# A change to a kernel

A Trainium2 kernel in Tile for eight cores. Each change is traced through the code before it is run; then its result is given, and at the end why.

## The inputs

From the reference program:

~~~python
D_MODEL = 1024
BATCH = 1
SEQ = 256
DEPTH = 2
GRID_W = 64
CTX_LEN = 256
RET_HEADS = 4
RET_QK_HEAD = 128
RET_V_HEAD = 256
RET_QK_WIDTH = RET_HEADS * RET_QK_HEAD
RET_V_WIDTH = RET_HEADS * RET_V_HEAD
CONV_WIDTH = 1024
CONV_TAPS = 3
D_FF = 2816
CHUNK = 128
N_MOD = 9
ROPE_BASE = 10000.0
NORM_EPS = 1e-6
IN_SECTIONS = (RET_QK_WIDTH, RET_V_WIDTH, RET_QK_WIDTH, RET_V_WIDTH, CONV_WIDTH, CONV_WIDTH, CONV_WIDTH, D_MODEL, D_MODEL)
IN_WIDTH = 2 * RET_QK_WIDTH + 2 * RET_V_WIDTH + 3 * CONV_WIDTH + 2 * D_MODEL
KV_WIDTH = RET_QK_WIDTH + RET_V_WIDTH
kernel_name = "hybrid_retention_shortconv_macaron_dit"
_drawn_inputs = setup_float32
def setup_float32(seed: int = 0) -> dict:
    key = jax.random.key(0)
    ks = jax.random.split(key, 20)
    def nrm(k, shape, scale=1.0):
        return jax.random.normal(k, shape, jnp.float32) * scale
    base_decay = jnp.log1p(-jnp.power(2.0, -5.0 - jnp.arange(RET_HEADS, dtype=jnp.float32)))
    return {
        "x": nrm(ks[0], (BATCH, SEQ, D_MODEL)),
        "c": nrm(ks[1], (BATCH, D_MODEL)),
        "ctx": nrm(ks[2], (BATCH, CTX_LEN, D_MODEL)),
        "c_ctx": nrm(ks[3], (D_MODEL,)),
        "norm_w": 1.0 + nrm(ks[4], (DEPTH, 3, D_MODEL), 0.05),
        "w_mod": nrm(ks[5], (DEPTH, D_MODEL, N_MOD * D_MODEL), 0.3 * D_MODEL ** -0.5),
        "b_mod": nrm(ks[6], (DEPTH, N_MOD * D_MODEL), 0.02),
        "ffn1_w_up": nrm(ks[7], (DEPTH, D_MODEL, 2 * D_FF), D_MODEL ** -0.5),
        "ffn1_w_down": nrm(ks[8], (DEPTH, D_FF, D_MODEL), D_FF ** -0.5),
        "w_in": nrm(ks[9], (DEPTH, D_MODEL, IN_WIDTH), D_MODEL ** -0.5),
        "ret_log_decay": base_decay[None, None, :] * (1.0 + nrm(ks[10], (DEPTH, 2, RET_HEADS), 0.05)),
        "conv_w": nrm(ks[11], (DEPTH, CONV_TAPS, CONV_WIDTH), CONV_TAPS ** -0.5),
        "w_ret_out": nrm(ks[12], (DEPTH, RET_V_WIDTH, D_MODEL), RET_V_WIDTH ** -0.5),
        "w_conv_out": nrm(ks[13], (DEPTH, CONV_WIDTH, D_MODEL), CONV_WIDTH ** -0.5),
        "w_out": nrm(ks[14], (DEPTH, D_MODEL, D_MODEL), D_MODEL ** -0.5),
        "ffn2_w_up": nrm(ks[15], (DEPTH, D_MODEL, 2 * D_FF), D_MODEL ** -0.5),
        "ffn2_w_down": nrm(ks[16], (DEPTH, D_FF, D_MODEL), D_FF ** -0.5),
        "final_norm_w": 1.0 + nrm(ks[17], (D_MODEL,), 0.05),
    }
def setup_float32(seed=0):
    import zlib
    import numpy as np
    out = dict(_drawn_inputs(seed))
    spreads = {}
    factors = {'c_ctx': 3.007, 'norm_w': 2.982}
    for name, (base, spread) in spreads.items():
        noise = np.random.default_rng([zlib.crc32(name.encode()), seed]).standard_normal(out[name].shape)
        drawn = base * np.exp(spread * noise) if base else spread * noise
        out[name] = __import__('jax').numpy.asarray(drawn.astype(out[name].dtype))
    for name, factor in factors.items():
        out[name] = (out[name] * factor).astype(out[name].dtype)
    return out
def setup_inputs():
    return {k: jnp.asarray(v).astype(jnp.bfloat16) for k, v in setup_float32(0).items()}
~~~

## The kernel

This version passes the check below. Lines that stand in the diff are not repeated here, as marked.

~~~python
import math
import numpy as np
import concourse.bass as bass
from concourse import mybir
from concourse.kernels.custom_comms import mesh
BF = mybir.dt.bfloat16
F32 = mybir.dt.float32
I32 = mybir.dt.int32
ACT = mybir.ActivationFunctionType
OP = mybir.AluOpType
G8 = [list(range(8))]
P, KT, T, TS = 128, 8, 256, 32
# ... lines 13 to 18 stand in the diff
def rope_tables():
    n_freq = 32
    inv = (10000.0 ** (-np.arange(n_freq, dtype=np.float32) / n_freq)).astype(np.float32)
    tok = np.arange(256)
    cos = np.zeros((128, 256), np.float32)
    sin = np.zeros((128, 256), np.float32)
    for blk, pos in ((0, tok // 64), (64, tok % 64)):
        ang = pos[None, :].astype(np.float32) * inv[:, None]
        cos[blk:blk + 32] = np.cos(ang)
        cos[blk + 32:blk + 64] = np.cos(ang)
        sin[blk:blk + 32] = -np.sin(ang)
        sin[blk + 32:blk + 64] = np.sin(ang)
    return cos, sin
def rel_tables():
    j = np.arange(128)[:, None, None]
    rf = np.zeros((2, 128, 4, 128), np.float32)
    rb = np.zeros((2, 128, 4, 128), np.float32)
    mf = np.zeros((2, 128, 4, 128), np.float32)
    mb = np.zeros((2, 128, 4, 128), np.float32)
    for half in range(2):
        i = half * 128 + np.arange(128)[None, None, :]
        jt = np.arange(2)[None, :, None]
        key = jt * 128 + j
        rf[half, :, 0:2] = i + 256 - key
        rb[half, :, 0:2] = 256 - i + key
        mf[half, :, 0:2] = 1.0
        mb[half, :, 0:2] = 1.0
        rf[half, :, 2:4] = np.maximum(i - key, 0)
        rb[half, :, 2:4] = np.maximum(key - i, 0)
        mf[half, :, 2:4] = (i >= key)
        mb[half, :, 2:4] = (key >= i)
    s = 128.0 ** -0.5
    return np.stack([rf, rb], 2).reshape(2, 128, 1024), np.stack([mf * s, mb * s], 2).reshape(2, 128, 1024)
def kernel(tc, ins, outs):
    nc = tc.nc
    out = outs[0]
    cos_np, sin_np = rope_tables()
    rel_np, msk_np = rel_tables()
    cos_d = nc.inline_tensor(cos_np, name="cos_tab")
    sin_d = nc.inline_tensor(sin_np, name="sin_tab")
    rel_d = nc.inline_tensor(rel_np, name="rel_tab")
    msk_d = nc.inline_tensor(msk_np, name="msk_tab")
    import ml_dtypes
    perm = np.zeros((128, 128), np.float32)
    for p in range(128):
        perm[p ^ 32, p] = 1.0
    cst = np.concatenate([np.eye(128, dtype=np.float32), perm], 1).astype(ml_dtypes.bfloat16)
    cst_d = nc.inline_tensor(cst, name="cst_tab")
    import contextlib
    with contextlib.ExitStack() as es:
        wp = es.enter_context(tc.sbuf_pool(name="wp", bufs=1))
# ... lines 70 to 102 stand in the diff
            ld(wmA[:, k:k + 4], wm0[:, k:k + 4, bass.ds(sp_pid * 256, 256)])
        W = {}
        def load_up(l, f):
            wu = wp.tile([128, 2, 8, FF], BF, name="wu", tag="wu", bufs=3)
            src = ins["ffn%d_w_up" % f][l].rearrange("(k p) m -> p k m", p=128)
            for k in range(0, 8, 2):
                for ab in range(2):
                    ld(wu[:, ab, k:k + 2], src[:, k:k + 2, bass.ds(sp_pid * FF + ab * 2816, FF)])
            W["u", l, f] = wu
        def load_down(l, f):
# ... lines 113 to 119 stand in the diff
            wk = wp.tile([128, 8, 128], BF, name="wk", tag="wk", bufs=2)
            wv = wp.tile([128, 8, 256], BF, name="wv", tag="wv", bufs=2)
# ... lines 122 to 184 stand in the diff
            sh = mv[:, base:base + 8, ci]
            sc = mv[:, base + 8:base + 16, ci]
            A = cp.tile([128, 8], F32, name="A_%d%d%s" % (l, i, s))
            w = vec[:, (l * 3 + i) * 8:(l * 3 + i) * 8 + 8]
            nc.vector.scalar_tensor_tensor(A[:], sc, 1.0, w, OP.add, OP.mult)
            AB[l, i, s] = (A, sh)
        GT = {}
        def derive_gate(l, i, s, mv, base):
            ci = 0 if s == "x" else 1
            g = cp.tile([128, 8], F32, name="G_%d%d%s" % (l, i, s))
            nc.vector.tensor_scalar(g[:], mv[:, base:base + 8, ci], 0.5, None, OP.mult)
            GT[l, i, s] = g
        def bc_f(a):
            return a.unsqueeze(2).to_broadcast([128, 8, 32])
        def rsqrt(dst, src, n):
            x = ap.tile([128, 128], F32, name="rqx", tag="rqx", bufs=1)
            nc.vector.tensor_scalar(x[:, 0:n], src, EPS, None, OP.add)
            y = ap.tile([128, 128], F32, name="rqy", tag="rqy", bufs=1)
            nc.vector.tensor_scalar(y[:, 0:n].bitcast(I32), x[:, 0:n].bitcast(I32), -0.5, float(0x5F375A86), OP.mult, OP.add)
            t = ap.tile([128, 128], F32, name="rqt", tag="rqt", bufs=1)
            for it in range(2):
                nc.vector.scalar_tensor_tensor(t[:, 0:n], x[:, 0:n], -0.5, y[:, 0:n], OP.mult, OP.mult)
                nc.vector.tensor_tensor(t[:, 0:n], t[:, 0:n], y[:, 0:n], OP.mult)
                nc.vector.scalar_tensor_tensor(dst if it == 1 else y[:, 0:n], t[:, 0:n], 1.5, y[:, 0:n], OP.add, OP.mult)
# ... lines 209 to 219 stand in the diff
            if B is None:
                nc.vector.tensor_tensor(send, xa[:], rb, OP.mult)
# ... lines 222 to 330 stand in the diff
            nc.vector.memset(u[:, 0:1], 0.0)
            nc.vector.memset(u[:, 257:258], 0.0)
            nc.vector.tensor_tensor(u[:, 1:257], cs[:], psc[:, 256:512], OP.mult)
            cw = [vec[:, 56 + l * 3 + t:57 + l * 3 + t] for t in range(3)]
            cy = ap.tile([128, 256], F32, name="cy", tag="e1", bufs=8)
# ... lines 336 to 474 stand in the diff
~~~

## The check

Each version is built for the chip and then run in the instruction-level simulator with its race detector on. The run must end, and the outputs must be finite and agree with the reference within bounds. A version can fail by a data race, a semaphore race, a deadlock, NaN or inf, wrong values, a read of memory that it has not written, or a refusal by the build. The simulator fills memory that was never written with NaN and refuses most reads of bytes that still belong to an earlier tile. Tile gives a tile its slot at its first write; tiles of one tag take their slots in the order in which the code first writes them, while other ready work may be reordered; a deadlock over slots is found when the kernel is built.

## Change 1, to the kernel above

~~~diff
--- before.py
+++ after.py
@@ -13,6 +13,7 @@
 FF = 352
 EPS = 1e-6
 KSZ = (128, 128, 96)
+K3 = ((0, 3), (3, 6), (6, 8))
 def input_shard_spec():
     ax = ("core_a", "core_b", "hbm")
     return {"x": (None, ax, None), "ctx": (None, ax, None)}
@@ -70,33 +71,38 @@
         cp = es.enter_context(tc.sbuf_pool(name="cp", bufs=1))
         ap = es.enter_context(tc.sbuf_pool(name="ap", bufs=2))
         pA = es.enter_context(tc.psum_pool(name="pA", bufs=5))
-        pB = es.enter_context(tc.psum_pool(name="pB", bufs=3))
+        pB = es.enter_context(tc.psum_pool(name="pB", bufs=2))
+        es.enter_context(tc.manual_schedule(engines={mybir.EngineType.PE, mybir.EngineType.DVE, mybir.EngineType.Activation}))
         sp_pid = nc.sync.partition_id()
         ac_pid = nc.scalar.partition_id()
         dv_pid = nc.vector.partition_id()
+        po_pid = nc.gpsimd.partition_id()
         sp_h = nc.sync.snap(sp_pid // 2)
-        cc = cp.tile([16, 128], BF, name="cc")
+        cc = cp.tile([18, 128], BF, name="cc")
         nc.scalar.dma_start(out=cc[0:8, :], in_=ins["c"][0].rearrange("(k p) -> k p", p=128))
         nc.scalar.dma_start(out=cc[8:16, :], in_=ins["c_ctx"][:].rearrange("(k p) -> k p", p=128))
+        bm = [ins["b_mod"][l].rearrange("(t p) -> t p", p=128) for l in range(2)]
+        nc.scalar.dma_start(out=cc[16:18, :], in_=bm[0][bass.ds(ac_pid * 2, 2), :])
         cst_t = cp.tile([128, 256], BF, name="cst_t")
         nc.scalar.dma_start(out=cst_t[:], in_=cst_d[:, :])
         ident = cst_t[:, 0:128]
         permt = cst_t[:, 128:256]
         xin = {}
-        for s, nm in (("c", "ctx"), ("x", "x")):
-            xin[s] = ap.tile([32, 1024], BF, name="xin_" + s, tag="ds")
+        for s, nm in (("x", "x"), ("c", "ctx")):
+            xin[s] = ap.tile([32, 1024], BF, name="xin_" + s, tag="b4", bufs=8)
             nc.scalar.dma_start(out=xin[s][:], in_=ins[nm][0])
-        st = cp.tile([80, 128], BF, name="st")
-        nc.scalar.dma_start(out=st[0:48, :], in_=ins["norm_w"].rearrange("l i (k p) -> (l i k) p", p=128))
-        bm = [ins["b_mod"][l].rearrange("(t p) -> t p", p=128) for l in range(2)]
-        nc.scalar.dma_start(out=st[62:64, :], in_=bm[0][bass.ds(ac_pid * 2, 2), :])
-        nc.scalar.dma_start(out=st[64:71, :], in_=bm[0][bass.ds(ac_pid * 7 + 16, 7), :])
-        nc.scalar.dma_start(out=st[71:80, :], in_=bm[1][bass.ds(ac_pid * 9, 9), :])
-        nc.scalar.dma_start(out=st[48:56, :], in_=ins["final_norm_w"].rearrange("(k p) -> k p", p=128))
-        nc.scalar.dma_start(out=st[56:62, :], in_=ins["conv_w"].rearrange("l t c -> (l t) c")[:, bass.ds(ac_pid * 128, 128)])
+        st = cp.tile([78, 128], BF, name="st")
+        nc.gpsimd.dma_start(out=st[0:48, :], in_=ins["norm_w"].rearrange("l i (k p) -> (l i k) p", p=128))
+        nc.gpsimd.dma_start(out=st[62:69, :], in_=bm[0][bass.ds(po_pid * 7 + 16, 7), :])
+        nc.gpsimd.dma_start(out=st[69:78, :], in_=bm[1][bass.ds(po_pid * 9, 9), :])
+        nc.gpsimd.dma_start(out=st[48:56, :], in_=ins["final_norm_w"].rearrange("(k p) -> k p", p=128))
+        nc.gpsimd.dma_start(out=st[56:62, :], in_=ins["conv_w"].rearrange("l t c -> (l t) c")[:, bass.ds(po_pid * 128, 128)])
+        warm = cp.tile([128, 8], F32, name="warm")
+        nc.vector.memset(warm[:], 0.0)
+        nc.scalar.activation(warm[:], warm[:], ACT.Silu)
         def ld(dst, src):
             nc.sync.dma_start(out=dst, in_=src)
-        wmA = wp.tile([128, 8, 256], BF, name="wmA")
+        wmA = wp.tile([128, 8, 256], BF, name="wmA", tag="wd", bufs=3)
         wm0 = ins["w_mod"][0].rearrange("(k p) m -> p k m", p=128)
         wm1 = ins["w_mod"][1].rearrange("(k p) m -> p k m", p=128)
         for k in range(0, 8, 4):
@@ -113,7 +119,8 @@
             wd = wp.tile([128, 3, 1024], BF, name="wd", tag="wd", bufs=3)
             src = ins["ffn%d_w_down" % f][l]
             for k in range(3):
-                ld(wd[0:KSZ[k], k], src[bass.ds(sp_pid * FF + k * 128, KSZ[k]), :])
+                for a in (0, 512):
+                    ld(wd[0:KSZ[k], k, a:a + 512], src[bass.ds(sp_pid * FF + k * 128, KSZ[k]), a:a + 512])
             W["d", l, f] = wd
         def load_mix(l):
             src = ins["w_in"][l].rearrange("(k p) m -> p k m", p=128)
@@ -122,63 +129,77 @@
             wq = wp.tile([128, 8, 128], BF, name="wq", tag="wq", bufs=2)
             wg = wp.tile([128, 8, 256], BF, name="wg", tag="wg", bufs=2)
             wc = wp.tile([128, 5, 8, 128], BF, name="wc", tag="wc", bufs=2)
-            for k in range(0, 8, 4):
-                ld(wk[:, k:k + 4], src[:, k:k + 4, bass.ds(sp_h * 128, 128)])
-            for k in range(0, 8, 4):
-                ld(wv[:, k:k + 4], src[:, k:k + 4, bass.ds(sp_h * 256 + 512, 256)])
-            for k in range(0, 8, 4):
-                ld(wq[:, k:k + 4], src[:, k:k + 4, bass.ds(sp_h * 128 + 1536, 128)])
+            for a, b in K3:
+                ld(wk[:, a:b], src[:, a:b, bass.ds(sp_h * 128, 128)])
+            for a, b in K3:
+                ld(wq[:, a:b], src[:, a:b, bass.ds(sp_h * 128 + 1536, 128)])
+            for a, b in K3:
+                ld(wv[:, a:b], src[:, a:b, bass.ds(sp_h * 256 + 512, 256)])
             for c in (1, 2, 0):
-                for k in range(0, 8, 4):
-                    ld(wc[:, c, k:k + 4], src[:, k:k + 4, bass.ds(sp_pid * 128 + 3072 + c * 1024, 128)])
-            for k in range(0, 8, 4):
-                ld(wg[:, k:k + 4], src[:, k:k + 4, bass.ds(sp_h * 256 + 2048, 256)])
+                for a, b in K3:
+                    ld(wc[:, c, a:b], src[:, a:b, bass.ds(sp_pid * 128 + 3072 + c * 1024, 128)])
+            for a, b in K3:
+                ld(wg[:, a:b], src[:, a:b, bass.ds(sp_h * 256 + 2048, 256)])
             for c in (3, 4):
-                for k in range(0, 8, 4):
-                    ld(wc[:, c, k:k + 4], src[:, k:k + 4, bass.ds(sp_pid * 128 + 3072 + c * 1024, 128)])
+                for a, b in K3:
+                    ld(wc[:, c, a:b], src[:, a:b, bass.ds(sp_pid * 128 + 3072 + c * 1024, 128)])
             wro = wp.tile([128, 8, 128], BF, name="wro", tag="wro", bufs=2)
             wco = wp.tile([128, 8, 128], BF, name="wco", tag="wco", bufs=2)
             for t, n in ((wro, "w_ret_out"), (wco, "w_conv_out")):
                 s2 = ins[n][l].rearrange("(k p) m -> p k m", p=128)
-                for k in range(0, 8, 4):
-                    ld(t[:, k:k + 4], s2[:, k:k + 4, bass.ds(sp_pid * 128, 128)])
+                for a, b in K3:
+                    ld(t[:, a:b], s2[:, a:b, bass.ds(sp_pid * 128, 128)])
             wo = wp.tile([128, 1024], BF, name="wo", tag="wo", bufs=2)
-            ld(wo[:], ins["w_out"][l][bass.ds(sp_pid * 128, 128), :])
+            for a in (0, 512):
+                ld(wo[:, a:a + 512], ins["w_out"][l][bass.ds(sp_pid * 128, 128), a:a + 512])
             W["m", l] = (wk, wv, wq, wg, wc, wro, wco, wo)
+        def load_mod(wsrc, n, base):
+            w = wp.tile([128, 8, 1152], BF, name="wmB", tag="wmB", bufs=1)
+            h = n * 64
+            for k in range(8):
+                for a in (0, h):
+                    ld(w[:, k, a:a + h], wsrc[:, k, bass.ds(sp_pid * (2 * h) + (base + a), h)])
+            return w
         load_up(0, 1)
+        wmB = load_mod(wm0, 7, 2048)
         load_down(0, 1)
-        wmB = wp.tile([128, 8, 1152], BF, name="wmB", tag="wmB", bufs=1)
-        for k in range(8):
-            ld(wmB[:, k, 0:896], wm0[:, k, bass.ds(sp_pid * 896 + 2048, 896)])
+        clk = {"t": 0.0}
+        def mm(o, w, m, start, stop, n):
+            nc.tensor.matmul(o, w, m, start=start, stop=stop)
+            clk["t"] += max(n, 64) / 1950.0
+        def acc(o, w, y, n, kk=8):
+            for k in range(kk):
+                mm(o, w(k), y(k), k == 0, k == kk - 1, n)
         ones = cp.tile([128, 128], BF, name="ones")
         nc.vector.memset(ones[:], 1.0 / 1024.0)
         ones2 = cp.tile([128, 128], BF, name="ones2")
         nc.vector.memset(ones2[:], 1.0 / 256.0)
-        pt = pB.tile([128, 16], BF, name="pt", tag="pb")
-        nc.tensor.transpose(pt[:], cc[:], cst_t[0:16, 0:16])
+        pt = pB.tile([128, 18], BF, name="pt", tag="pb")
+        nc.tensor.transpose(pt[:], cc[:], cst_t[0:18, 0:18])
         cT = cp.tile([128, 8, 2], BF, name="cT")
-        nc.scalar.activation(cT[:], pt[:].rearrange("p (c k) -> p k c", c=2), ACT.Silu)
-        pt2 = pB.tile([128, 80], BF, name="pt2", tag="pb")
-        nc.tensor.transpose(pt2[:], st[:], cst_t[0:80, 0:80])
-        vec = cp.tile([128, 80], F32, name="vec")
-        nc.vector.tensor_copy(vec[:], pt2[:])
+        nc.scalar.activation(cT[:], pt[:, 0:16].rearrange("p (c k) -> p k c", c=2), ACT.Silu)
+        vecA = cp.tile([128, 2], F32, name="vecA")
+        nc.vector.tensor_copy(vecA[:], pt[:, 16:18])
         xr = {}
-        for s in ("c", "x"):
+        for s in ("x", "c"):
             px = pB.tile([128, 8, 32], BF, name="px", tag="pb")
             for k in range(8):
                 nc.tensor.transpose(px[:, k, :], xin[s][:, k * 128:(k + 1) * 128], cst_t[0:32, 0:32])
             xr[s] = cp.tile([128, 8, 32], F32, name="xr_" + s)
             nc.vector.tensor_copy(xr[s][:], px[:])
-        def mods(wt, off, n, bcol, name):
-            ps = pB.tile([128, n, 2], F32, name="psmod", tag="pb")
+        def mods(wt, n, bias, name):
+            ps = pB.tile([128, n, 2], F32, name="psmod", tag="pm", bufs=1)
             for t in range(n):
                 for k in range(8):
-                    nc.tensor.matmul(ps[:, t, :], wt[:, k, off + t * 128:off + (t + 1) * 128], cT[:, k, :], start=(k == 0), stop=(k == 7))
+                    mm(ps[:, t, :], wt[:, k, t * 128:(t + 1) * 128], cT[:, k, :], k == 0, k == 7, 2)
+                if t % 3 == 2:
+                    yield 0.0
             sd = cp.tile([128, n * 2], F32, name="sd_" + name)
-            nc.vector.tensor_tensor(sd[:].rearrange("p (t c) -> p t c", c=2), ps[:], vec[:, bcol:bcol + n].unsqueeze(2).to_broadcast([128, n, 2]), OP.add)
+            nc.vector.tensor_tensor(sd[:].rearrange("p (t c) -> p t c", c=2), ps[:], bias.unsqueeze(2).to_broadcast([128, n, 2]), OP.add)
             rv = cp.tile([128, 8, n * 2], F32, name="rv_" + name)
             mesh.tile_mesh_allgather_device(tc, rv[:], sd[:], "R p f -> S p R f", replica_groups=G8, stream="m")
-            return rv[:].rearrange("p r (t c) -> p (r t) c", c=2)
+            MV[name] = rv[:].rearrange("p r (t c) -> p (r t) c", c=2)
+        MV = {}
         AB = {}
         def derive(l, i, s, mv, base):
             ci = 0 if s == "x" else 1
@@ -209,11 +230,12 @@
         def norm_send(s, A, B, send):
             sq = ap.tile([128, 8, 32], BF, name="sq", tag="sq")
             nc.scalar.activation(sq[:], xr[s][:], ACT.Square)
+            xa = ap.tile([128, 8, 32], F32, name="xa", tag="xa_" + s, bufs=1)
+            nc.vector.tensor_tensor(xa[:], xr[s][:], bc_f(A), OP.mult)
+            yield L_SQ
             ps = pB.tile([128, 32], F32, name="psn", tag="pb")
             for k in range(8):
-                nc.tensor.matmul(ps[:], ones[:], sq[:, k, :], start=(k == 0), stop=(k == 7))
-            xa = ap.tile([128, 8, 32], F32, name="xa", tag="e1", bufs=8)
-            nc.vector.tensor_tensor(xa[:], xr[s][:], bc_f(A), OP.mult)
+                mm(ps[:], ones[:], sq[:, k, :], k == 0, k == 7, 32)
             rs = ap.tile([128, 32], F32, name="rs", tag="rs")
             rsqrt(rs[:], ps[:], 32)
             rb = rs[:].unsqueeze(1).to_broadcast([128, 8, 32])
@@ -222,109 +244,140 @@
             else:
                 nc.vector.tensor_tensor(xa[:], xa[:], rb, OP.mult)
                 nc.vector.tensor_tensor(send, xa[:], bc_f(B), OP.add)
+        L_SQ, L_NORM, L_A2A, L_ACT = 1.1, 5.2, 3.3, 1.1
+        Y = {}
         def norm_gather(s, l, i):
             A, B = AB[l, i, s]
             sd = ap.tile([128, 256], BF, name="ysend", tag="ysend")
-            norm_send(s, A[:], B, sd[:].rearrange("p (k t) -> p k t", k=8))
-            yb = ap.tile([128, 8, 256], BF, name="yb", tag="yb_" + s, bufs=1)
+            yield from norm_send(s, A[:], B, sd[:].rearrange("p (k t) -> p k t", k=8))
+            yb = ap.tile([128, 8, 256], BF, name="yb", tag="b4", bufs=8)
             mesh.tile_mesh_allgather_device(tc, yb[:], sd[:], "R p f -> S p R f", replica_groups=G8, stream=s)
-            return yb[:].rearrange("p r (k t) -> p r k t", k=8)
-        def reduce_update(s, l, i, ds):
-            ar = ap.tile([128, 8, 256], BF, name="ar", tag="ar")
+            Y[s] = yb[:].rearrange("p r (k t) -> p r k t", k=8)
+            yield L_NORM
+        def reduce_update(s, ds, late_gate):
+            ar = ap.tile([128, 8, 256], BF, name="ar", tag="b4", bufs=8)
             mesh.tile_mesh_alltoall_device(tc, ar[:], ds[:], replica_groups=G8, stream=s)
+            yield L_A2A
+            if late_gate is not None:
+                yield ("ev", "mod0")
             ps = pB.tile([128, 256], F32, name="pssum", tag="pb")
-            for r in range(8):
-                nc.tensor.matmul(ps[:], ident, ar[:, r, :], start=(r == 0), stop=(r == 7))
-            tmp = ap.tile([128, 8, 32], F32, name="tmpu", tag="e1", bufs=8)
-            nc.vector.tensor_tensor(tmp[:], ps[:].rearrange("p (k t) -> p k t", k=8), bc_f(GT[l, i, s][:]), OP.mult)
-            nc.vector.tensor_tensor(xr[s][:], xr[s][:], tmp[:], OP.add)
-        def evac_rows(ds, q, ps):
-            dst = ds[:].rearrange("p s (m t) -> p s m t", t=32)[:, :, 2 * q:2 * q + 2, :]
+            acc(ps[:], lambda r: ident, lambda r: ar[:, r, :], 256)
+            psv = ps[:].rearrange("p (k t) -> p k t", k=8)
+            if late_gate is not None:
+                tmp = ap.tile([128, 8, 32], F32, name="tmpu", tag="e1", bufs=8)
+                nc.vector.tensor_tensor(tmp[:], psv, bc_f(late_gate()), OP.mult)
+                nc.vector.tensor_tensor(xr[s][:], xr[s][:], tmp[:], OP.add)
+            else:
+                nc.vector.tensor_tensor(xr[s][:], xr[s][:], psv, OP.add)
+        def evac_rows(ds, q, ps, gate):
+            dst = ds[:].rearrange("p s (m t) -> p s m t", t=32)
             src = ps[:].rearrange("p (m s t) -> p s m t", m=2, s=8)
-            if q % 2 == 0:
-                nc.vector.tensor_copy(dst, src)
-            else:
-                nc.scalar.copy(dst, src)
-        def mm256(ps, w, y, kk=8):
-            for k in range(kk):
-                nc.tensor.matmul(ps, w(k), y(k), start=(k == 0), stop=(k == kk - 1))
-        def ffn(s, l, f, y):
+            if gate is None:
+                (nc.scalar.copy if q % 2 else nc.vector.tensor_copy)(dst[:, :, 2 * q:2 * q + 2, :], src)
+                return
+            m = 2 * q
+            nc.vector.tensor_scalar(dst[:, :, m, :], src[:, :, 0, :], gate[:, m:m + 1], None, OP.mult)
+            nc.scalar.activation(dst[:, :, m + 1, :], src[:, :, 1, :], ACT.Copy, scale=gate[:, m + 1:m + 2])
+        def full(ps):
+            return ps.rearrange("p (r t) -> p r t", r=8)
+        def ffn(s, l, f):
+            i = 0 if f == 1 else 2
+            y = Y[s]
             wu, wd = W["u", l, f], W["d", l, f]
             hh = ap.tile([128, 3, 256], BF, name="hh", tag="hh")
             for m in range(3):
                 z = KSZ[m]
                 ps = pA.tile([128, 512], F32, name="psup", tag="pa")
                 for ab in range(2):
-                    o = ps[0:z, ab * 256:(ab + 1) * 256].rearrange("p (r t) -> p r t", r=8)
-                    mm256(o, lambda k: wu[:, ab, k, m * 128:m * 128 + z], lambda k: y[:, :, k, :])
+                    acc(full(ps[0:z, ab * 256:(ab + 1) * 256]), lambda k: wu[:, ab, k, m * 128:m * 128 + z], lambda k: y[:, :, k, :], 256)
                 sa = ap.tile([128, 256], F32, name="sa", tag="e1", bufs=8)
                 nc.scalar.activation(sa[0:z], ps[0:z, 0:256], ACT.Silu)
                 nc.vector.tensor_tensor(hh[0:z, m], sa[0:z], ps[0:z, 256:512], OP.mult)
-            ds = ap.tile([128, 8, 256], BF, name="ds", tag="ds")
+                yield L_ACT if m == 2 else 0.0
+            late = l == 0 and f == 1
+            gate = None if late else GT[l, i, s]
+            ds = ap.tile([128, 8, 256], BF, name="ds", tag="b4", bufs=8)
             for q in range(4):
                 ps = pA.tile([128, 512], F32, name="psdn", tag="pa")
                 for j in range(2):
                     mt = 2 * q + j
-                    mm256(ps[:, j * 256:(j + 1) * 256], lambda k: wd[0:KSZ[k], k, mt * 128:(mt + 1) * 128], lambda k: hh[0:KSZ[k], k], kk=3)
-                evac_rows(ds, q, ps)
-            reduce_update(s, l, 0 if f == 1 else 2, ds)
+                    acc(ps[:, j * 256:(j + 1) * 256], lambda k: wd[0:KSZ[k], k, mt * 128:(mt + 1) * 128], lambda k: hh[0:KSZ[k], k], 256, kk=3)
+                evac_rows(ds, q, ps, gate)
+                if q == 1:
+                    yield 0.0
+            yield from reduce_update(s, ds, (lambda: GT[l, i, s][:]) if late else None)
         KV = {}
-        def mixer_kv(s, l, y):
-            wk, wv = W["m", l][0:2]
-            ps = pA.tile([128, 512], F32, name="psk", tag="pa")
-            mm256(ps[:, 0:256].rearrange("p (r t) -> p r t", r=8), lambda k: wk[:, k], lambda k: y[:, :, k, :])
-            kT = ap.tile([128, 256], BF, name="kT", tag="kT_" + s, bufs=1)
-            if s == "x":
-                kb = ap.tile([128, 256], BF, name="kb", tag="e1", bufs=8)
-                nc.scalar.copy(kb[:], ps[:, 0:256])
-                rope(kT[:], kb[:], cos_k[:], sin_k[:], 256)
-            else:
-                nc.scalar.copy(kT[:], ps[:, 0:256])
-            vv = ap.tile([128, 2, 256], BF, name="vv", tag="vv_" + s, bufs=1)
-            ps = pA.tile([128, 512], F32, name="psv", tag="pa")
-            for dt in range(2):
-                mm256(ps[:, dt * 256:(dt + 1) * 256].rearrange("p (r t) -> p r t", r=8), lambda k: wv[:, k, dt * 128:(dt + 1) * 128], lambda k: y[:, :, k, :])
-            vT = ap.tile([128, 2, 256], BF, name="vT", tag="e1", bufs=8)
-            nc.scalar.copy(vT[:].rearrange("p a b -> p (a b)"), ps[:])
-            pv = pB.tile([128, 512], BF, name="pv", tag="pb")
-            for tt in range(2):
-                for dt in range(2):
-                    nc.tensor.transpose(pv[:, tt * 256 + dt * 128:tt * 256 + (dt + 1) * 128], vT[:, dt, tt * 128:(tt + 1) * 128], ident)
-            nc.scalar.copy(vv[:].rearrange("p a b -> p (a b)"), pv[:])
-            KV[s] = (kT, vv)
         def rope(dst, tb, cos, sin, n):
             pr = pB.tile([128, 256], F32, name="prope", tag="pb")
-            nc.tensor.matmul(pr[:, 0:n], permt, tb, start=True, stop=True)
+            mm(pr[:, 0:n], permt, tb, True, True, n)
             t1 = ap.tile([128, 256], F32, name="rt1", tag="e1", bufs=8)
             nc.vector.tensor_tensor(t1[:, 0:n], tb, cos, OP.mult)
             t2 = ap.tile([128, 256], F32, name="rt2", tag="e1", bufs=8)
             nc.vector.tensor_tensor(t2[:, 0:n], pr[:, 0:n], sin, OP.mult)
             nc.vector.tensor_tensor(dst, t1[:, 0:n], t2[:, 0:n], OP.add)
-        def mixer(s, l, y):
+        def proj_k(s, l):
+            wk = W["m", l][0]
+            y = Y[s]
+            ps = pA.tile([128, 512], F32, name="psk", tag="pa")
+            acc(full(ps[:, 0:256]), lambda k: wk[:, k], lambda k: y[:, :, k, :], 256)
+            kT = ap.tile([128, 256], BF, name="kT", tag="kT_" + s, bufs=1)
+            if s == "x":
+                kb = ap.tile([128, 256], BF, name="kb", tag="e1", bufs=8)
+                nc.scalar.copy(kb[:], ps[:, 0:256])
+                return kT, kb
+            nc.scalar.copy(kT[:], ps[:, 0:256])
+            return kT, None
+        def proj_v(s, l):
+            wv = W["m", l][1]
+            y = Y[s]
+            ps = pA.tile([128, 512], F32, name="psv", tag="pa")
+            for dt in range(2):
+                acc(full(ps[:, dt * 256:(dt + 1) * 256]), lambda k: wv[:, k, dt * 128:(dt + 1) * 128], lambda k: y[:, :, k, :], 256)
+            vT = ap.tile([128, 2, 256], BF, name="vT", tag="e1", bufs=8)
+            nc.scalar.copy(vT[:].rearrange("p a b -> p (a b)"), ps[:])
+            return vT
+        def flip_v(s, vT):
+            vv = ap.tile([128, 2, 256], BF, name="vv", tag="vv_" + s, bufs=1)
+            pv = pB.tile([128, 512], BF, name="pv", tag="pb")
+            for tt in range(2):
+                for dt in range(2):
+                    nc.tensor.transpose(pv[:, tt * 256 + dt * 128:tt * 256 + (dt + 1) * 128], vT[:, dt, tt * 128:(tt + 1) * 128], ident)
+                    clk["t"] += 0.07
+            nc.scalar.copy(vv[:].rearrange("p a b -> p (a b)"), pv[:])
+            return vv
+        def ctx_kv(l):
+            kT, _ = proj_k("c", l)
+            vT = proj_v("c", l)
+            yield L_ACT
+            KV["c", l] = (kT, flip_v("c", vT))
+            EV["kv", l] = clk["t"] + 1.0
+        def mixer(s, l):
+            y = Y[s]
             wk, wv, wq, wg, wc, wro, wco, wo = W["m", l]
-            mixer_kv(s, l, y)
             yh = ap.tile([128, 4, 8, 32], BF, name="yh", tag="yh", bufs=1)
             yf = y.rearrange("p r k t -> p r (k t)")
             nc.vector.tensor_copy(yh[:].rearrange("p r k t -> p r (k t)"), yf[:, bass.ds((dv_pid % 2) * 4, 4), :])
+            kT, kb = proj_k(s, l)
+            vT = proj_v(s, l)
+            yield 0.0
             ps = pA.tile([128, 512], F32, name="psq", tag="pa")
-            mm256(ps[:, 0:128].rearrange("p (r t) -> p r t", r=4), lambda k: wq[:, k], lambda k: yh[:, :, k, :])
+            acc(ps[:, 0:128].rearrange("p (r t) -> p r t", r=4), lambda k: wq[:, k], lambda k: yh[:, :, k, :], 128)
             qT = ap.tile([128, 128], BF, name="qT", tag="qT")
             if s == "x":
+                rope(kT[:], kb[:], cos_k[:], sin_k[:], 256)
                 qb = ap.tile([128, 128], BF, name="qb", tag="qb")
                 nc.scalar.copy(qb[:], ps[:, 0:128])
-                rope(qT[:], qb[:], cos_q[:], sin_q[:], 128)
             else:
                 nc.scalar.copy(qT[:], ps[:, 0:128])
+            vv = flip_v(s, vT)
+            KV[s, l] = (kT, vv)
+            if s == "c":
+                EV["kv", l] = clk["t"] + 1.0
             psc = pA.tile([128, 512], F32, name="psc", tag="pa")
             for j, c in enumerate((1, 2)):
-                mm256(psc[:, j * 256:(j + 1) * 256].rearrange("p (r t) -> p r t", r=8), lambda k: wc[:, c, k], lambda k: y[:, :, k, :])
-            keys = ([("c", 0, 0), ("c", 1, 1)] if s == "x" else []) + [(s, 0, 2), (s, 1, 3)]
-            j0 = keys[0][2]
-            pss = pA.tile([128, 512], F32, name="pss", tag="pa")
-            for (ks, jt, slot) in keys:
-                nc.tensor.matmul(pss[:, slot * 128:(slot + 1) * 128], KV[ks][0][:, jt * 128:(jt + 1) * 128], qT[:], start=True, stop=True)
-            pT = ap.tile([128, 512], BF, name="pT", tag="pT")
-            nc.vector.tensor_tensor(pT[:, j0 * 128:], pss[:, j0 * 128:], DM[l][:, j0 * 128:], OP.mult)
+                acc(full(psc[:, j * 256:(j + 1) * 256]), lambda k: wc[:, c, k], lambda k: y[:, :, k, :], 256)
+            if s == "x":
+                rope(qT[:], qb[:], cos_q[:], sin_q[:], 128)
             cs = ap.tile([128, 256], F32, name="cs", tag="e1", bufs=8)
             nc.scalar.copy(cs[:], psc[:, 0:256])
             u = ap.tile([128, 258], F32, name="u", tag="e1", bufs=8)
@@ -336,139 +389,196 @@
             nc.vector.tensor_scalar(cy[:], u[:, 0:256], cw[0], None, OP.mult)
             nc.vector.scalar_tensor_tensor(cy[:], u[:, 1:257], cw[1], cy[:], OP.mult, OP.add)
             nc.vector.scalar_tensor_tensor(cy[:], u[:, 2:258], cw[2], cy[:], OP.mult, OP.add)
+            yield 0.0
             psb = pA.tile([128, 512], F32, name="psb", tag="pa")
-            mm256(psb[:, 0:256].rearrange("p (r t) -> p r t", r=8), lambda k: wc[:, 0, k], lambda k: y[:, :, k, :])
+            acc(full(psb[:, 0:256]), lambda k: wc[:, 0, k], lambda k: y[:, :, k, :], 256)
             csd = ap.tile([128, 256], BF, name="csd", tag="csd")
             nc.vector.tensor_tensor(csd[:], cy[:], psb[:, 0:256], OP.mult)
-            cv = ap.tile([128, 8, 256], BF, name="cv", tag="cv", bufs=1)
+            cv = ap.tile([128, 8, 256], BF, name="cv", tag="b4", bufs=8)
             mesh.tile_mesh_allgather_device(tc, cv[:], csd[:], "R p f -> S p R f", replica_groups=G8, stream=s)
             psg = pA.tile([128, 512], F32, name="psg", tag="pa")
             for dt in range(2):
-                mm256(psg[:, dt * 128:(dt + 1) * 128].rearrange("p (r t) -> p r t", r=4), lambda k: wg[:, k, dt * 128:(dt + 1) * 128], lambda k: yh[:, :, k, :])
+                acc(psg[:, dt * 128:(dt + 1) * 128].rearrange("p (r t) -> p r t", r=4), lambda k: wg[:, k, dt * 128:(dt + 1) * 128], lambda k: yh[:, :, k, :], 128)
             sg = ap.tile([128, 256], F32, name="sg", tag="e1", bufs=8)
             nc.scalar.activation(sg[:], psg[:, 0:256], ACT.Silu)
+            yield 0.0
+            if s == "x":
+                yield ("ev", ("kv", l))
+            keys = ([("c", 0, 0), ("c", 1, 1)] if s == "x" else []) + [(s, 0, 2), (s, 1, 3)]
+            j0 = keys[0][2]
+            pss = pA.tile([128, 512], F32, name="pss", tag="pa")
+            for (ks, jt, slot) in keys:
+                mm(pss[:, slot * 128:(slot + 1) * 128], KV[ks, l][0][:, jt * 128:(jt + 1) * 128], qT[:], True, True, 128)
+            pT = ap.tile([128, 512], BF, name="pT", tag="pT")
+            nc.vector.tensor_tensor(pT[:, j0 * 128:], pss[:, j0 * 128:], DM[l][:, j0 * 128:], OP.mult)
+            pgt = pA.tile([128, 512], F32, name="pgt", tag="pa")
+            acc(full(pgt[:, 0:256]), lambda k: wc[:, 3, k], lambda k: y[:, :, k, :], 256)
             pso = pA.tile([128, 512], F32, name="pso", tag="pa")
             for dt in range(2):
                 for n, (ks, jt, slot) in enumerate(keys):
-                    nc.tensor.matmul(pso[:, dt * 128:(dt + 1) * 128], KV[ks][1][:, jt, dt * 128:(dt + 1) * 128], pT[:, slot * 128:(slot + 1) * 128], start=(n == 0), stop=(n == len(keys) - 1))
+                    mm(pso[:, dt * 128:(dt + 1) * 128], KV[ks, l][1][:, jt, dt * 128:(dt + 1) * 128], pT[:, slot * 128:(slot + 1) * 128], n == 0, n == len(keys) - 1, 128)
             osq = ap.tile([128, 256], BF, name="osq", tag="osq")
             nc.scalar.activation(osq[:], pso[:, 0:256], ACT.Square)
+            og = ap.tile([128, 256], F32, name="og", tag="e1", bufs=8)
+            nc.vector.tensor_tensor(og[:], pso[:, 0:256], sg[:], OP.mult)
+            acc(full(pgt[:, 256:512]), lambda k: wc[:, 4, k], lambda k: y[:, :, k, :], 256)
             psn = pB.tile([128, 128], F32, name="psn2", tag="pb")
             for dt in range(2):
-                nc.tensor.matmul(psn[:], ones2[:], osq[:, dt * 128:(dt + 1) * 128], start=(dt == 0), stop=(dt == 1))
-            og = ap.tile([128, 256], F32, name="og", tag="e1", bufs=8)
-            nc.vector.tensor_tensor(og[:], pso[:, 0:256], sg[:], OP.mult)
+                mm(psn[:], ones2[:], osq[:, dt * 128:(dt + 1) * 128], dt == 0, dt == 1, 128)
             ro = ap.tile([128, 128], F32, name="ro", tag="ro")
             rsqrt(ro[:], psn[:], 128)
             osd = ap.tile([128, 256], BF, name="osd", tag="osd")
             nc.vector.tensor_tensor(osd[:].rearrange("p (d t) -> p d t", d=2), og[:].rearrange("p (d t) -> p d t", d=2), ro[:].unsqueeze(1).to_broadcast([128, 2, 128]), OP.mult)
-            oa = ap.tile([128, 8, 256], BF, name="oa", tag="oa", bufs=1)
+            oa = ap.tile([128, 8, 256], BF, name="oa", tag="b4", bufs=8)
             mesh.tile_mesh_allgather_device(tc, oa[:], osd[:], "R p f -> S p R f", replica_groups=G8, stream=s)
-            pgt = pA.tile([128, 512], F32, name="pgt", tag="pa")
-            for j, c in enumerate((3, 4)):
-                mm256(pgt[:, j * 256:(j + 1) * 256].rearrange("p (r t) -> p r t", r=8), lambda k: wc[:, c, k], lambda k: y[:, :, k, :])
-            gt = ap.tile([128, 512], F32, name="gt", tag="gt", bufs=2)
+            gt = ap.tile([128, 512], BF, name="gt", tag="gt_" + s, bufs=1)
             nc.scalar.activation(gt[:], pgt[:], ACT.Tanh, scale=0.5)
+            t_o = clk["t"] + 5.0
+            yield 0.0
             py = pA.tile([128, 512], F32, name="py", tag="pa")
-            mm256(py[:, 256:512], lambda k: wco[:, k], lambda k: cv[:, k, :])
+            acc(py[:, 256:512], lambda k: wco[:, k], lambda k: cv[:, k, :], 256)
+            yield max(0.0, t_o - clk["t"])
             oav = oa[:].rearrange("p (h a) (d t) -> p h d a t", a=2, d=2)
-            mm256(py[:, 0:256].rearrange("p (a t) -> p a t", a=2), lambda k: wro[:, k], lambda k: oav[:, k // 2, k % 2])
-            mg = ap.tile([128, 512], F32, name="mg", tag="gt", bufs=2)
+            acc(py[:, 0:256].rearrange("p (a t) -> p a t", a=2), lambda k: wro[:, k], lambda k: oav[:, k // 2, k % 2], 256)
+            mg = ap.tile([128, 512], F32, name="mg", tag="mg", bufs=2)
             nc.vector.scalar_tensor_tensor(mg[:], gt[:], 1.0, py[:], OP.add, OP.mult)
             mb = ap.tile([128, 256], BF, name="mb", tag="mb")
             nc.vector.tensor_tensor(mb[:], mg[:, 0:256], mg[:, 256:512], OP.add)
-            ds = ap.tile([128, 8, 256], BF, name="ds", tag="ds")
+            yield 1.4
+            ds = ap.tile([128, 8, 256], BF, name="ds", tag="b4", bufs=8)
             for q in range(4):
                 ps = pA.tile([128, 512], F32, name="pswo", tag="pa")
                 for j in range(2):
                     mt = 2 * q + j
-                    nc.tensor.matmul(ps[:, j * 256:(j + 1) * 256], wo[:, mt * 128:(mt + 1) * 128], mb[:], start=True, stop=True)
-                evac_rows(ds, q, ps)
-            reduce_update(s, l, 1, ds)
-        mA = mods(wmA, 0, 2, 62, "a")
-        for s in ("c", "x"):
-            derive(0, 0, s, mA, 0)
-        y = {}
-        y["c"] = norm_gather("c", 0, 0)
-        y["x"] = norm_gather("x", 0, 0)
-        mB = mods(wmB, 0, 7, 64, "b")
-        for s in ("c", "x"):
-            derive_gate(0, 0, s, mB, 0)
-            derive(0, 1, s, mB, 8)
-            derive_gate(0, 1, s, mB, 24)
-            derive(0, 2, s, mB, 32)
-            derive_gate(0, 2, s, mB, 48)
-        cos_k = cp.tile([128, 256], F32, name="cos_k")
-        sin_k = cp.tile([128, 256], F32, name="sin_k")
-        cos_q = cp.tile([128, 128], F32, name="cos_q")
-        sin_q = cp.tile([128, 128], F32, name="sin_q")
-        nc.scalar.dma_start(out=cos_k[:], in_=cos_d[:, :])
-        nc.scalar.dma_start(out=sin_k[:], in_=sin_d[:, :])
-        ac_half = nc.scalar.snap(ac_pid % 2)
-        ac_h = nc.scalar.snap(ac_pid // 2)
-        nc.scalar.dma_start(out=cos_q[:], in_=cos_d[:, bass.ds(ac_half * 128, 128)])
-        nc.scalar.dma_start(out=sin_q[:], in_=sin_d[:, bass.ds(ac_half * 128, 128)])
-        rmt = wp.tile([128, 4, 512], F32, name="rmt", tag="wu", bufs=3)
-        rel, msk = rmt[:, 0:2], rmt[:, 2:4]
-        nc.scalar.dma_start(out=rel, in_=rel_d[bass.ds(ac_half, 1)].rearrange("a p (d f) -> p (a d) f", d=2))
-        nc.scalar.dma_start(out=msk, in_=msk_d[bass.ds(ac_half, 1)].rearrange("a p (d f) -> p (a d) f", d=2))
-        lgb = cp.tile([128, 4], BF, name="lgb")
-        lsrc = ins["ret_log_decay"].rearrange("l d h -> (l d) h")[:, bass.ds(ac_h, 1)]
-        nc.scalar.dma_start(out=lgb[:].unsqueeze(2), in_=lsrc.partition_broadcast(128))
-        lg = cp.tile([128, 4], F32, name="lg")
-        nc.vector.tensor_copy(lg[:], lgb[:])
+                    mm(ps[:, j * 256:(j + 1) * 256], wo[:, mt * 128:(mt + 1) * 128], mb[:], True, True, 256)
+                evac_rows(ds, q, ps, GT[l, 1, s])
+            yield from reduce_update(s, ds, None)
+        EV = {}
+        def run(gens):
+            live = [[r, g, None] for r, g in gens]
+            while live:
+                best = None
+                for e in live:
+                    r = e[0]
+                    if e[2] is not None:
+                        if e[2] not in EV:
+                            continue
+                        r = max(r, EV[e[2]])
+                    if best is None or max(r, clk["t"]) < best[0] - 1e-9:
+                        best = (max(r, clk["t"]), e)
+                assert best is not None, "emission stuck"
+                clk["t"], e = best
+                e[2] = None
+                try:
+                    v = next(e[1])
+                    if isinstance(v, tuple):
+                        e[2], e[0] = v[1], clk["t"]
+                    else:
+                        e[0] = clk["t"] + v
+                except StopIteration:
+                    live.remove(e)
+        for _ in mods(wmA, 2, vecA[:], "a"):
+            pass
+        pt2 = pB.tile([128, 78], BF, name="pt2", tag="pb")
+        nc.tensor.transpose(pt2[:], st[:], cst_t[0:78, 0:78])
+        vec = cp.tile([128, 78], F32, name="vec")
+        nc.vector.tensor_copy(vec[:], pt2[:])
+        for s in ("x", "c"):
+            derive(0, 0, s, MV["a"], 0)
+        for s in ("x", "c"):
+            for _ in norm_gather(s, 0, 0):
+                pass
+        clk["t"] = 12.0
         DM = []
-        for l in range(2):
-            e = [ap.tile([128, 512], F32, name="dexp%d" % d, tag="gt", bufs=2) for d in range(2)]
-            for d in range(2):
-                nc.scalar.activation(e[d][:], rel[:, d], ACT.Exp, scale=lg[:, 2 * l + d:2 * l + d + 1])
-                nc.vector.tensor_tensor(e[d][:], e[d][:], msk[:, d], OP.mult)
-            dm = cp.tile([128, 512], F32, name="DM%d" % l)
-            nc.vector.tensor_tensor(dm[:], e[0][:], e[1][:], OP.add)
-            DM.append(dm)
+        tab = {}
+        def tables():
+            for nm, w in (("cos_k", 256), ("sin_k", 256), ("cos_q", 128), ("sin_q", 128)):
+                tab[nm] = cp.tile([128, w], F32, name=nm)
+            nc.gpsimd.dma_start(out=tab["cos_k"][:], in_=cos_d[:, :])
+            nc.gpsimd.dma_start(out=tab["sin_k"][:], in_=sin_d[:, :])
+            po_half = nc.gpsimd.snap(po_pid % 2)
+            po_h = nc.gpsimd.snap(po_pid // 2)
+            nc.gpsimd.dma_start(out=tab["cos_q"][:], in_=cos_d[:, bass.ds(po_half * 128, 128)])
+            nc.gpsimd.dma_start(out=tab["sin_q"][:], in_=sin_d[:, bass.ds(po_half * 128, 128)])
+            rmt = wp.tile([128, 4, 512], F32, name="rmt", tag="wu", bufs=3)
+            rel, msk = rmt[:, 0:2], rmt[:, 2:4]
+            lgb = cp.tile([128, 4], BF, name="lgb")
+            lsrc = ins["ret_log_decay"].rearrange("l d h -> (l d) h")[:, bass.ds(po_h, 1)]
+            nc.gpsimd.dma_start(out=lgb[:].unsqueeze(2), in_=lsrc.partition_broadcast(128))
+            nc.gpsimd.dma_start(out=rel, in_=rel_d[bass.ds(po_half, 1)].rearrange("a p (d f) -> p (a d) f", d=2))
+            nc.gpsimd.dma_start(out=msk, in_=msk_d[bass.ds(po_half, 1)].rearrange("a p (d f) -> p (a d) f", d=2))
+            lg = cp.tile([128, 4], F32, name="lg")
+            yield 0.0
+            nc.vector.tensor_copy(lg[:], lgb[:])
+            for l in range(2):
+                e = [ap.tile([128, 512], F32, name="dexp%d" % d, tag="mg", bufs=2) for d in range(2)]
+                for d in range(2):
+                    nc.scalar.activation(e[d][:], rel[:, d], ACT.Exp, scale=lg[:, 2 * l + d:2 * l + d + 1])
+                    nc.vector.tensor_tensor(e[d][:], e[d][:], msk[:, d], OP.mult)
+                dm = cp.tile([128, 512], F32, name="DM%d" % l)
+                nc.vector.tensor_tensor(dm[:], e[0][:], e[1][:], OP.add)
+                DM.append(dm)
+        tg = tables()
+        next(tg)
+        cos_k, sin_k, cos_q, sin_q = (tab[n] for n in ("cos_k", "sin_k", "cos_q", "sin_q"))
+        def mods0():
+            yield from mods(wmB, 7, vec[:, 62:69], "b")
+            for s in ("x", "c"):
+                derive_gate(0, 0, s, MV["b"], 0)
+                derive(0, 1, s, MV["b"], 8)
+                derive_gate(0, 1, s, MV["b"], 24)
+                derive(0, 2, s, MV["b"], 32)
+                derive_gate(0, 2, s, MV["b"], 48)
+            EV["mod0"] = clk["t"] + 3.0
+        def mods1():
+            yield from mods(wm1t, 9, vec[:, 69:78], "c")
+            for s in ("x", "c"):
+                derive(1, 0, s, MV["c"], 0)
+                derive(1, 1, s, MV["c"], 24)
+                derive_gate(1, 0, s, MV["c"], 16)
+            derive_gate(1, 1, "x", MV["c"], 40)
+            derive(1, 2, "x", MV["c"], 48)
+            derive_gate(1, 2, "x", MV["c"], 64)
+            EV["mod1"] = clk["t"] + 3.0
+        def masks():
+            yield 0.0
+            for _ in tg:
+                pass
         load_mix(0)
         load_up(0, 2)
         load_down(0, 2)
-        wm = wp.tile([128, 8, 1152], BF, name="wmB", tag="wmB", bufs=1)
-        for k in range(8):
-            ld(wm[:, k, :], wm1[:, k, bass.ds(sp_pid * 1152, 1152)])
-        def step_ffn(s, l, f, nxt):
-            ffn(s, l, f, y[s])
-            if nxt is not None:
-                y[s] = norm_gather(s, *nxt)
-        step_ffn("c", 0, 1, (0, 1))
-        step_ffn("x", 0, 1, (0, 1))
-        m1 = mods(wm, 0, 9, 71, "c")
-        for s in ("c", "x"):
-            derive(1, 0, s, m1, 0)
-            derive(1, 1, s, m1, 24)
-            derive_gate(1, 0, s, m1, 16)
-        derive_gate(1, 1, "x", m1, 40)
-        derive(1, 2, "x", m1, 48)
-        derive_gate(1, 2, "x", m1, 64)
+        wm1t = load_mod(wm1, 9, 0)
         load_up(1, 1)
         load_down(1, 1)
         load_mix(1)
         load_up(1, 2)
         load_down(1, 2)
-        for s in ("c", "x"):
-            mixer(s, 0, y[s])
-            y[s] = norm_gather(s, 0, 2)
-        step_ffn("c", 0, 2, (1, 0))
-        step_ffn("x", 0, 2, (1, 0))
-        step_ffn("c", 1, 1, (1, 1))
-        step_ffn("x", 1, 1, (1, 1))
-        mixer_kv("c", 1, y["c"])
-        mixer("x", 1, y["x"])
-        y["x"] = norm_gather("x", 1, 2)
-        step_ffn("x", 1, 2, None)
+        def stream(s):
+            yield from ffn(s, 0, 1)
+            yield from norm_gather(s, 0, 1)
+            yield from mixer(s, 0)
+            yield from norm_gather(s, 0, 2)
+            yield from ffn(s, 0, 2)
+            yield ("ev", "mod1")
+            yield from norm_gather(s, 1, 0)
+            yield from ffn(s, 1, 1)
+            yield from norm_gather(s, 1, 1)
+            if s == "c":
+                yield from ctx_kv(1)
+                return
+            yield from mixer(s, 1)
+            yield from norm_gather(s, 1, 2)
+            yield from ffn(s, 1, 2)
+        run([(16.0, mods0()), (12.0, stream("x")), (12.5, stream("c")), (22.0, masks()), (55.0, mods1())])
         yf = ap.tile([128, 8, 32], BF, name="yfin", tag="yfin", bufs=1)
-        norm_send("x", vec[:, 48:56], None, yf[:])
+        for _ in norm_send("x", vec[:, 48:56], None, yf[:]):
+            pass
         pf = pB.tile([32, 1024], BF, name="pfin", tag="pb")
         for k in range(8):
             nc.tensor.transpose(pf[:, k * 128:(k + 1) * 128], yf[:, k, :], ident)
-        fs = ap.tile([32, 1024], BF, name="fs", tag="gt", bufs=2)
+        fs = ap.tile([32, 1024], BF, name="fs", tag="mg", bufs=2)
         nc.vector.tensor_copy(fs[:], pf[:])
         fa = wp.tile([32, 8, 1024], BF, name="fa", tag="wmB", bufs=1)
         mesh.tile_mesh_allgather_device(tc, fa[:], fs[:], "R p f -> S p R f", replica_groups=G8, stream="x")
         nc.sync.dma_start(out=out[0].rearrange("(r p) f -> p r f", p=32), in_=fa[:])
+        print("emission clock", clk["t"])
~~~

### Trace

1. The diff, in order.
- `K3` is a new constant.
- `pB` goes from 3 to 2 banks, and a new tag `pm` has `bufs=1`. `manual_schedule` puts PE, DVE and Activation in code order.
- `cc` grows to 18 rows, `st` shrinks to 78, and several loads move to gpsimd. `warm` is new. `xin` moves to tag `b4` (8 slots), and `wmA` moves to tag `wd`.
- Weight loads are cut differently, and `load_mod` is new.
- `mods` becomes a generator writing `MV`. `norm_send`, `norm_gather`, `ffn`, `mixer` and `reduce_update` become generators. Gates move into `evac_rows`.
- `yb`, `ds`, `ar`, `cv` and `oa` share `b4`. `gt` becomes bf16, one per stream. `mg` has its own tag.
- `run` interleaves streams by an emission clock. `load_mix(1)` and the other later loads are now written before `run`.

2. Small tables. `cc` rows 0:8, 8:16 and 16:18 are all written. `pt` is [128,18], an even count of bf16 from the bank's start, so every transpose pair is an aligned word. `pt2` with 78 is also even. `st` rows 0:48, 48:56, 56:62, 62:69 and 69:78 leave no hole. `vec[:, 62:69]` holds bm0 rows 16+7·pid, matching wmB; `vec[:, 69:78]` holds bm1 rows 9·pid; `vecA` holds bm0 rows 2·pid, matching wmA. Closed.

3. Loads. `K3` covers 0..7 with no overlap. `load_mod(wm0, 7, 2048)`: h=448, starts pid·896+2048 and +448 more, the old 896 columns. For n=9: h=576, pid·1152 and +576. The `wd` halves cover 1024. Closed.

4. PSUM. 5 + 2 + 1 = 8 banks, each tile at most 2 KiB (`pfin` is 1024 bf16, exactly one bank). The Trainium skill on PSUM gives eight banks. Accumulation groups sharing a bank (`psmod`, `py`, `pgt`) run one after another on disjoint columns. A later start clears bits, not data, so `py[:, 256:512]` survives the later group in `py[:, 0:256]`, even across the yield.

5. Can in-order engines lock on a slot? Code order is a valid order if, at each first write, the tag has a slot whose readers stand earlier in the code. Live tiles at yields decide this.
- `pa`: only `py` crosses a yield, one per stream. A segment holds at most `pss`, `pgt`, `pso`; with the other stream's `py` that is 4 of 5.
- `pb`: nothing crosses a yield. In segment two, `prope`, `pv` and `prope` follow each other; all readers of the first precede the third in code.
- `e1`: `kb` and `vT`, or `cy`, or `sg` cross. The peak inside a segment is about five, and the other stream adds at most two, so at most 7 of 8.
- `b4`: a mixer holds `yb`, `cv`, `oa`; ffn holds `yb`, `ds` or `ds`, `ar`. At most about 6 of 8, with `xin` read out before the first `yb`.
- `sq`, `hh`, `qT`, `mb`: one per stream, two slots. `xa`, `gt`, `kT` and `vv` are per stream.
- `mg`: `dexp0` and `dexp1` live together, but `masks` runs that part without a yield.

6. `pm` with one slot: can mods1 begin while mods0 holds it? mods0 is first in the list and wins ties (`< best[0] - 1e-9`), so from 16 it runs all three pieces before anything else. Closed.

7. `yh` has `bufs=1` but crosses yields: written in segment one, read by `psq` and by `psg` two yields later. If c's mixer opened between, DVE would stand at c's copy. The clock is run by hand, with 0.131 per 256-wide matmul.
- x at 12.0: m=0 to 14.1, m=1 to 16.2. mods0 to 18.0, mod0 event at 21.0. x m=2 to 20.1.
- c's first block to 22.2, x down to 25.4, ready again at 28.7. c up to 29.6. x update to 30.7. masks complete at 30.7.
- c's down half to 32.3, x norm to 32.5, ready at 37.7. c's other half to 34.1, ready at 37.4, update to 38.4, ready at 39.5.
- x mixer starts at 38.4. Its zero yields tie with c, and x stands earlier in the list. Segments one to three end near 46.8, including `psg`. Then x waits for `("kv", 0)`.
- c's norm, then c's mixer near 52.3, after every read of x's `yh`.
In layer 1, c runs `ctx_kv` in place of the mixer, and it has no `yh`. Closed by the tie rule and these times.

8. Events. c's layer-0 mixer sets `EV["kv", 0]` before its `psc`, releasing x. mods1 starts at 55 in a gap where both streams wait; it needs no stream event, so `mod1` always comes. c's `ctx_kv(1)` sets `("kv", 1)`. The assertion is not reached. `DM` is filled near 30.7, before the first `DM[l]` read near 58. `AB[0, 1]` and the late gate are read after `mod0`; layer-1 names after `mod1`. `kT_c` of layer 1 overwrites layer 0 only after x's layer-0 scores stand in the code.

9. Loads written before their slot's last readers: wm1t takes wmB's only slot while mods0 comes later in code; wu(1,1) takes wu(0,1)'s; wd(1,2) takes wd(0,1)'s. Does this close a cycle? SP is not in the manual set, a tile's release depends on all its accessors wherever they stand, and those readers need only already loaded weights. In SP order wm1t waits on mods0, wu(1,1) on the first ffns, wu(1,2) on `rmt`, whose readers run in masks: none waits on a later load. No cycle follows. How the collectives use queues is not printed.

10. Values. With a gate, `dst[:, :, m, :]` takes `src[:, :, 0, :]` times `gate[:, m:m+1]`; the partition is the channel within tile m, as in `xr`'s layout. Scaling before the sum over cores equals scaling after it, except for bf16 rounding. The layer-0 first ffn keeps its gate after the sum. DVE and ACT read one bank here; the tile dependencies serialize a same-bank pair. The ACT copy with a [128,1] fp32 scale is within what the Trainium skill's ScalarE page gives for ACTIVATE operands. The bf16 `gt` costs about 2^-9 in a tanh; small.

11. Operands and space. gpsimd touches only SBUF and DRAM. `b4` is 8·4 KiB, as `ds`+`ar`+`yb`+`cv`+`oa` was. `xa` adds 2 KiB and `gt` 2 KiB, while `wmA` gives back 4 KiB. Growth is nil apart from tiny tiles.

12. Weighing. No certain fault was found. The riskiest new access is c's `yh` write under in-order engines with one slot; x's earlier place in `run`'s list, which wins ties, puts all of x's reads first. The remaining risk is builder behaviour around the early weight loads. The forecast is a pass.

Verdict before the run: it passes the check (chance of passing: 82 in 100).

### Result

The version passed the check.

## Why change 1 passed

A near version deadlocked:

~~~text
concourse.bass_interp.DeadlockException: Deadlock detected!
Tile mg_1258 (needed by I-1259, InstTensorScalarPtr from kernel.py::444) is waiting for a slot of tag 'gt' of pool 'ap' (bufs=2); all of that tag's slots are held by gt_1145, gt_1248.
If the tiles on a line above must be live at the same time, raise bufs= for their tag or give some of them another tag.
Core 0, ins I-1261, InstTensorTensor from kernel.py::446 deadlocked waiting for instruction I-1259, InstTensorScalarPtr from kernel.py::444 to complete in instruction I-1261
[cut]
~~~

From that version to this one (the hunks that bear on the fault; 6 others are left out):

~~~diff
--- before.py
+++ after.py
@@ -430,7 +430,7 @@
             osd = ap.tile([128, 256], BF, name="osd", tag="osd")
             nc.vector.tensor_tensor(osd[:].rearrange("p (d t) -> p d t", d=2), og[:].rearrange("p (d t) -> p d t", d=2), ro[:].unsqueeze(1).to_broadcast([128, 2, 128]), OP.mult)
-            oa = ap.tile([128, 8, 256], BF, name="oa", tag="oa", bufs=1)
+            oa = ap.tile([128, 8, 256], BF, name="oa", tag="b4", bufs=8)
             mesh.tile_mesh_allgather_device(tc, oa[:], osd[:], "R p f -> S p R f", replica_groups=G8, stream=s)
-            gt = ap.tile([128, 512], F32, name="gt", tag="gt", bufs=2)
+            gt = ap.tile([128, 512], BF, name="gt", tag="gt_" + s, bufs=1)
             nc.scalar.activation(gt[:], pgt[:], ACT.Tanh, scale=0.5)
             t_o = clk["t"] + 5.0
@@ -441,10 +441,10 @@
             oav = oa[:].rearrange("p (h a) (d t) -> p h d a t", a=2, d=2)
             acc(py[:, 0:256].rearrange("p (a t) -> p a t", a=2), lambda k: wro[:, k], lambda k: oav[:, k // 2, k % 2], 256)
-            mg = ap.tile([128, 512], F32, name="mg", tag="gt", bufs=2)
+            mg = ap.tile([128, 512], F32, name="mg", tag="mg", bufs=2)
             nc.vector.scalar_tensor_tensor(mg[:], gt[:], 1.0, py[:], OP.add, OP.mult)
             mb = ap.tile([128, 256], BF, name="mb", tag="mb")
             nc.vector.tensor_tensor(mb[:], mg[:, 0:256], mg[:, 256:512], OP.add)
             yield 1.4
-            ds = ap.tile([128, 8, 256], BF, name="ds", tag="ds")
+            ds = ap.tile([128, 8, 256], BF, name="ds", tag="b4", bufs=8)
             for q in range(4):
                 ps = pA.tile([128, 512], F32, name="pswo", tag="pa")
~~~

The place that broke in the near version is the merge gate: `gt` is written, and only after a `yield 0.0` and `yield max(0.0, t_o - clk["t"])` does `mg` read it. Recounted, x writes its layer-0 `gt` near 61.3 and, after the `wco` half of `py`, resumes no earlier than about 66.3. c fills that gap and writes its own `gt` near 67.1, before x's `mg`.

In the near version `gt` and `mg` share tag 'gt' with two slots. Its message fits exactly: `mg_1258` waits while `gt_1145` and `gt_1248` hold both. The pairing (x's `gt`, c's `gt`, x's `mg`) is likely, since the message gives no stream. I-1259 is the first write of `mg`, and also the read that would free its own stream's `gt`. The other `gt` is freed by the first write of its own stream's `mg`, a later tile of the same tag, which cannot be written before I-1259.

Here `tag="gt_" + s, bufs=1` and `tag="mg"` separate them. `mg` is written and read into `mb` with no yield between. The rule, a tile waits for a free slot of its tag, comes from the message.

The original kernel shared the tag too, but `mixer(s, 0, y[s])` ran whole per stream, so each `gt` was read before the next was written.

On a chip. No chip run of this version is shown, and a pass in the simulator leaves that open.

The trace in hindsight. The forecast was right. Step 5 decided it, through "`xa`, `gt`, `kT` and `vv` are per stream", though for `mg` it worked only the `dexp` tiles and never placed both gates on the clock.

Step 8 is false at "mods1 starts at 55 in a gap where both streams wait". At 55 c is inside its first mixer segment (about 52.3 to 55.4); `mods1` is last in the list and loses ties, so it starts near 69.2.

Step 7's clock recounts to within a tenth. Step 12 ranked `yh` first; the near run does not refute that, but shows that the gate slots break under a shared tag. Step 9 left the unprinted collective queues open; this pass settles its load-order doubt for the simulator.

To carry over. When generators interleave two streams onto engines kept in code order, list for each tag the tiles live across every yield in both streams, and check that a slot remains for the tile whose write frees one.
